# A change to a kernel

A Trainium2 kernel in Tile for eight cores. Each change is traced through the code before it is run; then its result is given, and at the end why.

## The inputs

From the reference program:

~~~python
D_MODEL = 2048
BATCH = 1
SEQ = 1024
DEPTH = 1
D_MIX = D_MODEL
CONV_K = 4
S5_WIDTH = D_MIX // 4
S5_GROUP = 16
S5_NGROUPS = S5_WIDTH // S5_GROUP
S5_STATE = 64
S5_DT_MIN = 1e-3
S5_DT_MAX = 1e-1
ML_HEADS = 4
ML_DV = 192
ML_DQK = ML_DV // 2
ML_WIDTH = ML_HEADS * ML_DV
ML_QK_DIM = ML_HEADS * ML_DQK
ML_CHUNK = 64
SSD_WIDTH = D_MIX - S5_WIDTH - ML_WIDTH
SSD_HEADDIM = 64
SSD_HEADS = SSD_WIDTH // SSD_HEADDIM
SSD_GROUPS = 4
SSD_RATIO = SSD_HEADS // SSD_GROUPS
SSD_STATE = 128
SSD_CHUNK = 128
SSD_CONV_DIM = SSD_WIDTH + 2 * SSD_GROUPS * SSD_STATE
SSD_DT_MIN = 1e-3
SSD_DT_MAX = 1e-1
IN_SIZES = (S5_WIDTH, S5_WIDTH,
            2 * ML_QK_DIM, ML_WIDTH,
            ML_HEADS, ML_HEADS, ML_WIDTH,
            ML_WIDTH,
            SSD_CONV_DIM, SSD_HEADS, SSD_WIDTH)
N_IN = sum(IN_SIZES)
DEEPNORM_ALPHA = (2.0 * DEPTH) ** 0.25
DEEPNORM_BETA = (8.0 * DEPTH) ** -0.25
EPS = 1e-5
kernel_name = 'hybrid_s5_mlstm_ssd_parallel_heads'
~~~

The reference program's inputs, by name, type and shape, before any split over the cores:

~~~text
x: bfloat16 [1, 1024, 2048]
w_in: bfloat16 [1, 2048, 6676]
w_out: bfloat16 [1, 2048, 2048]
ln_g: bfloat16 [1, 2048]
ln_b: bfloat16 [1, 2048]
s5_lambda_re: bfloat16 [1, 32, 64]
s5_lambda_im: bfloat16 [1, 32, 64]
s5_log_step: bfloat16 [1, 32]
s5_b_re: bfloat16 [1, 32, 64, 16]
s5_b_im: bfloat16 [1, 32, 64, 16]
s5_c_re: bfloat16 [1, 32, 16, 64]
s5_c_im: bfloat16 [1, 32, 16, 64]
s5_d: bfloat16 [1, 512]
s5_w_glu: bfloat16 [1, 512, 512]
s5_b_glu: bfloat16 [1, 512]
ml_conv_w: bfloat16 [1, 4, 768]
ml_conv_b: bfloat16 [1, 768]
ml_i_bias: bfloat16 [1, 4]
ml_f_bias: bfloat16 [1, 4]
ml_norm_g: bfloat16 [1, 768]
ssd_conv_w: bfloat16 [1, 4, 1792]
ssd_conv_b: bfloat16 [1, 1792]
ssd_dt_bias: bfloat16 [1, 12]
ssd_a_log: bfloat16 [1, 12]
ssd_d: bfloat16 [1, 12]
ssd_norm_g: bfloat16 [1, 768]
~~~

## The kernel

This version passes the check below. Parts that the changes do not touch are left out, as marked.

~~~python
import numpy as np
import concourse.bass as bass
from concourse import mybir
from concourse.libnrt import (PhysicalAddress, get_dma_mask_from_physical, logical_to_physical_core_id)
from concourse.kernels.custom_comms.subchip_allgather import plan as pair_plan
from concourse.kernels.custom_comms.operand import DstId, remote_transfer
A = mybir.ActivationFunctionType
OP = mybir.AluOpType
BF = mybir.dt.bfloat16
F32 = mybir.dt.float32
RG = [list(range(8))]
D = 2048
T = 1024
ALPHA = 2.0 ** 0.25
EPS = 1e-5
C_U, C_ZS5, C_Q, C_K, C_V = 0, 512, 1024, 1408, 1792
C_I, C_F, C_O, C_Z = 2560, 2564, 2568, 3336
C_X, C_B, C_C, C_DT, C_ZS = 4104, 4872, 5384, 5896, 5908
HT = 512
NH = 2
BIG = 1.0e30
MAGIC = 12582912.0
TWO_PI = 6.283185
def input_shard_spec():
    return {}
def kernel(tc, ins, outs):
# ... lines 27 to 29 left out
    half = pid % 2
    V, S, P, G, SY = nc.vector, nc.scalar, nc.tensor, nc.gpsimd, nc.sync
    ds = bass.ds
# ... lines 33 to 44 left out
    with ExitStack() as es:
        es.enter_context(nc.allow_non_contiguous_dma(reason="parameter columns"))
        es.enter_context(nc.allow_low_precision(reason="bf16 activations"))
        cp = es.enter_context(tc.tile_pool(name="cp", bufs=1))
        ep_cm = tc.tile_pool(name="ep", bufs=1, side="right")
        ep = ep_cm.__enter__()
        st = ep
        dr = es.enter_context(tc.tile_pool(name="dr", bufs=2, space=bass.MemoryType.DRAM))
        psA = es.enter_context(tc.tile_pool(name="psA", bufs=3, space=bass.MemoryType.PSUM))
        psS = es.enter_context(tc.tile_pool(name="psS", bufs=1, space=bass.MemoryType.PSUM))
        psB = es.enter_context(tc.tile_pool(name="psB", bufs=4, space=bass.MemoryType.PSUM))
        def bank(dt=F32, n=512):
            return psB.tile([128, n], dt, name="pb", tag="pb")
        xt = [cp.tile([128, 8, T], BF, name="xt%d" % i) for i in range(2)]
        def xk(k, a, b):
            return xt[k // 8][:, k % 8, a:b]
        cst = cp.tile([128, 512], F32, name="cst")
        S.dma_start(out=cst[:], in_=cdram[:])
        wBC = ep.tile([128, 16, 128], BF, name="wBC")
        wQK = ep.tile([128, 16, 96], BF, name="wQK")
        wX = ep.tile([128, 16, 103], BF, name="wX")
        wU = ep.tile([128, 16, 128], BF, name="wU")
        wT = cp.tile([128, 16, 384], BF, name="wT")
        def wload(eng, t, o, n, col, k0=0, k1=16):
            eng.dma_start(out=t[:, k0:k1, o:o + n], in_=wr[:, k0:k1, ds(col, n)])
        def xload(eng, k):
            eng.dma_start_transpose(out=xt[k // 8][:, k % 8:k % 8 + 1, :], in_=x[:, k * 128:(k + 1) * 128])
# ... lines 72 to 88 left out
        NI = 17
        iot = st.tile([128, NI], F32, name="iot")
        G.iota(iot[:, 0:8], pattern=[[-1, 8]], base=7, channel_multiplier=0, allow_small_or_imprecise_dtypes=True)
        G.iota(iot[:, 8:17], pattern=[[1, 9]], base=0, channel_multiplier=0, allow_small_or_imprecise_dtypes=True)
        iok = st.tile([128, 129], F32, name="iok")
        G.iota(iok[:], pattern=[[1, 129]], base=0, channel_multiplier=0, allow_small_or_imprecise_dtypes=True)
        identf, trif, negm, onesf = cst[:, 0:128], cst[:, 128:256], cst[:, 256:384], cst[:, 384:512]
        identb = cp.tile([128, 128], BF, name="identb")
        V.tensor_copy(out=identb[:], in_=identf)
        NPAR = 64
        pbs, pars = [], []
        for i in range(4):
            pbi = st.tile([128, NPAR], BF, name="pb16%d" % i)
            V.memset(pbi[:], 0.0)
            pbs.append(pbi)
            pars.append(cp.tile([128, NPAR], F32, name="par%d" % i))
        def sect(c):
            return 0 if c < 25 else (1 if c < 34 else (2 if c < 40 else 3))
        def cload(p0, n, col, ap, eng=None):
            (eng or G).dma_start(out=pbs[sect(col)][p0:p0 + n, col:col + ap.shape[-1]], in_=ap)
        def conv_load(p0, n, col, wname, bname, c0):
            cload(p0, n, col, ins[wname][0][:, ds(c0, n)].rearrange("k c -> c k"))
        PLR, PLI, PST, PSD, PBG, PGM, PGS = 34, 36, 38, 40, 44, 48, 54
# ... lines 112 to 119 left out
        sB = st.tile([128, 2, 2, 16], BF, name="sB")
        for ri, nm in ((0, "s5_b_re"), (1, "s5_b_im")):
            G.dma_start(out=sB[:, ri], in_=ins[nm][0][ds(pid * 4, 4)].rearrange("(a g) p c -> (g p) a c", a=2))
        sC = st.tile([64, 2, 2, 64], BF, name="sC")
# ... lines 124 to 127 left out
        PQ, PK, PX, PB, PC = 0, 5, 10, 15, 20
        convb = {"Q": [(0, 96, "ml_conv_b", half * 384 + head * 96)],
                 "X": [(0, 64, "ssd_conv_b", ssd_main), (64, 96, "ssd_conv_b", ssd_shr)]}
        browB = ep.tile([1, 128], BF, name="browB")
        G.dma_start(out=browB[:], in_=ins["ssd_conv_b"][:, ds(half * 512 + head * 128 + 768, 128)])
        browQ = {}
        for nm, n in (("Q", 96), ("X", 96)):
            dg = ep.tile([128, 4, n], BF, name="dg" + nm)
# ... lines 136 to 142 left out
        conv_load(64, 32, PX, "ssd_conv_w", "ssd_conv_b", ssd_shr)
        def bload(col, ap):
            n = ap.shape[-1]
            G.dma_start(out=pbs[sect(col)][:, col:col + n], in_=ap.partition_broadcast(128))
        PI, PA, PD, PS = 25, 29, 31, 33
# ... lines 148 to 158 left out
        def pc(c, n=1, p=128):
            return pars[sect(c)][0:p, c:c + n]
        V.tensor_copy(out=pars[2][:], in_=pbs[2][:])
        V.tensor_scalar(out=pars[0][:, 0:25], in0=pbs[0][:, 0:25], scalar1=0.5, scalar2=None, op0=OP.mult)
        step = st.tile([128, 2], F32, name="step")
        S.activation(out=step[:], in_=pc(PST, 2), func=A.Exp)
        sre = st.tile([128, 2], F32, name="sre")
        V.tensor_mul(out=sre[:], in0=pc(PLR, 2), in1=step[:])
        sim = st.tile([128, 2], F32, name="sim")
        V.tensor_mul(out=sim[:], in0=pc(PLI, 2), in1=step[:])
        def frac(out, in_, off=0.0):
            t = st.tile(list(in_.shape), F32, name="frt", tag="frt%d" % (in_.free_size()))
            if off:
                V.tensor_scalar(out=out, in0=in_, scalar1=off, scalar2=None, op0=OP.add)
                in_ = out
            V.tensor_scalar(out=t[:], in0=in_, scalar1=MAGIC, scalar2=MAGIC, op0=OP.add, op1=OP.subtract)
            V.tensor_tensor(out=out, in0=in_, in1=t[:], op=OP.subtract)
        turn = st.tile([128, 2], F32, name="turn")
        V.tensor_scalar(out=turn[:], in0=sim[:], scalar1=float(1.0 / (2 * np.pi)), scalar2=None, op0=OP.mult)
        frac(turn[:], turn[:])
        ang = st.tile([128, 2, NI], F32, name="ang")
        V.tensor_tensor(out=ang[:], in0=iot[:].unsqueeze(1).to_broadcast([128, 2, NI]),
                        in1=turn[:].unsqueeze(2).to_broadcast([128, 2, NI]), op=OP.mult)
        frac(ang[:], ang[:])
        mag = st.tile([128, 2, NI], F32, name="mag")
        V.tensor_tensor(out=mag[:], in0=iot[:].unsqueeze(1).to_broadcast([128, 2, NI]),
                        in1=sre[:].unsqueeze(2).to_broadcast([128, 2, NI]), op=OP.mult)
        S.activation(out=mag[:], in_=mag[:], func=A.Exp)
        r8 = cp.tile([128, 2], F32, name="r8")
        S.activation(out=r8[:], in_=sre[:], func=A.Exp, scale=8.0)
        t8 = st.tile([128, 2], F32, name="t8")
        V.tensor_scalar(out=t8[:], in0=turn[:], scalar1=8.0, scalar2=None, op0=OP.mult)
        frac(t8[:], t8[:])
        angk = st.tile([128, 2, 129], F32, name="angk")
        V.tensor_tensor(out=angk[:], in0=iok[:].unsqueeze(1).to_broadcast([128, 2, 129]),
                        in1=t8[:].unsqueeze(2).to_broadcast([128, 2, 129]), op=OP.mult)
        frac(angk[:], angk[:])
        angc = st.tile([128, 2, NI], F32, name="angc")
        frac(angc[:], ang[:], 0.25)
        angkc = st.tile([128, 2, 129], F32, name="angkc")
        frac(angkc[:], angk[:], 0.25)
        pw = st.tile([128, 2, 2, NI], F32, name="pw")
        S.activation(out=pw[:, 0], in_=angc[:], func=A.Sin, scale=TWO_PI)
        S.activation(out=pw[:, 1], in_=ang[:], func=A.Sin, scale=TWO_PI)
        cosk = cp.tile([128, 2, 129], F32, name="cosk")
        S.activation(out=cosk[:], in_=angkc[:], func=A.Sin, scale=TWO_PI)
        sink = cp.tile([128, 2, 3, 129], F32, name="sink")
        last_sin = S.activation(out=sink[:, :, 0], in_=angk[:], func=A.Sin, scale=TWO_PI)
        V.tensor_scalar(out=sink[:, :, 1], in0=sink[:, :, 0], scalar1=-1.0, scalar2=None, op0=OP.mult)
# ... lines 208 to 210 left out
        q1 = st.tile([128, 8, 2], F32, name="q1")
        lr, li = pc(PLR, 2), pc(PLI, 2)
        V.tensor_scalar(out=q1[:, 0], in0=pw[:, 0, :, 9], scalar1=-1.0, scalar2=None, op0=OP.add)
        lbi = pw[:, 1, :, 9]
        V.tensor_mul(out=q1[:, 1], in0=lr, in1=lr)
        V.tensor_mul(out=q1[:, 2], in0=li, in1=li)
        V.tensor_add(out=q1[:, 1], in0=q1[:, 1], in1=q1[:, 2])
        V.reciprocal(out=q1[:, 1], in_=q1[:, 1])
        V.tensor_mul(out=q1[:, 2], in0=q1[:, 0], in1=lr)
        V.tensor_mul(out=q1[:, 3], in0=lbi, in1=li)
        V.tensor_add(out=q1[:, 2], in0=q1[:, 2], in1=q1[:, 3])
        V.tensor_mul(out=q1[:, 2], in0=q1[:, 2], in1=q1[:, 1])
        V.tensor_mul(out=q1[:, 3], in0=lbi, in1=lr)
        V.tensor_mul(out=q1[:, 4], in0=q1[:, 0], in1=li)
        V.tensor_sub(out=q1[:, 3], in0=q1[:, 3], in1=q1[:, 4])
        V.tensor_mul(out=q1[:, 3], in0=q1[:, 3], in1=q1[:, 1])
        qr = q1[:, 2].unsqueeze(2).to_broadcast([128, 2, 16])
        qi = q1[:, 3].unsqueeze(2).to_broadcast([128, 2, 16])
        bb = st.tile([128, 2, 2, 16], F32, name="bb")
        bt = st.tile([128, 2, 16], F32, name="bt")
        V.tensor_mul(out=bb[:, 0], in0=sB[:, 0], in1=qr)
        V.tensor_mul(out=bt[:], in0=sB[:, 1], in1=qi)
        V.tensor_sub(out=bb[:, 0], in0=bb[:, 0], in1=bt[:])
        bt2 = st.tile([128, 2, 16], F32, name="bt2")
        V.tensor_mul(out=bb[:, 1], in0=sB[:, 0], in1=qi)
        V.tensor_mul(out=bt2[:], in0=sB[:, 1], in1=qr)
        V.tensor_add(out=bb[:, 1], in0=bb[:, 1], in1=bt2[:])
        cT = st.tile([128, 2, 2, 16], F32, name="cT")
# ... lines 239 to 245 left out
        Bp = st.tile([128, 2, 2, 240], BF, name="Bp")
        V.memset(Bp[:], 0.0)
        CPz = st.tile([128, 2, 2, 256], BF, name="CPz")
# ... lines 249 to 251 left out
        VT = st.tile([128, 2, 2, 128], BF, name="VT")
        ta = st.tile([128, 9, 16], F32, name="ta")
        tb = st.tile([128, 9, 16], F32, name="tb")
        for pr in range(2):
            def pwb(ri, lo, n):
                return pw[:, ri, pr, lo:lo + n].unsqueeze(2).to_broadcast([128, n, 16])
            def mb(t, ri, n):
                return t[:, ri, pr].unsqueeze(1).to_broadcast([128, n, 16])
# ... lines 260 to 273 left out
        CPO = cp.tile([128, 2, 4, 128], BF, name="CPO")
# ... lines 275 to 278 left out
        Vs = cp.tile([128, 2, 2, 128], BF, name="Vs")
# ... lines 280 to 284 left out
        Tg = cp.tile([128, 4, 128], BF, name="Tg")
        hd = st.tile([128, 4], F32, name="hd")
        V.tensor_scalar(out=hd[:], in0=pbs[3][:, PSD:PSD + 4], scalar1=0.5, scalar2=None, op0=OP.mult)
# ... lines 288 to 297 left out
        Mext = cp.tile([128, 1 + T], F32, name="Mext")
        V.memset(Mext[:, 0:1], 0.0)
        Fc = cp.tile([128, 9], F32, name="Fc")
        V.memset(Fc[:, 0:1], 0.0)
        zcol = cp.tile([128, 1], F32, name="zcol")
        V.memset(zcol[:], 0.0)
        wO = cp.tile([128, 16, 1024], BF, name="wO")
        wG = cp.tile([128, 4, 512], BF, name="wG")
        wor = ins["w_out"][0].rearrange("(k p) n -> p k n", p=128)
        def proj_ch(wt, m, h, pool=None):
            ps = psA.tile([128, HT], F32, name="pa", tag="pa") if pool is None else pool.tile([128, HT], F32, name="s5p", tag="s5p")
            for k in range(16):
                P.matmul(out=ps[0:m, :], lhsT=wt[:, k, 0:m], rhs=xk(k, h * HT, (h + 1) * HT),
                         start=(k == 0), stop=(k == 15))
            return ps
        def pair_gather(cx, i, dst, src):
            for arm in tc.SwitchCoreId([mybir.EngineType.Pool], n=128):
                me = pair_plan(2, 0)[arm.pa.phys]
                trs = []
                for w in me.writes:
                    pa = PhysicalAddress.from_phys(w.dst)
                    trs.append(remote_transfer(dst_ids=[DstId(rid=pa.rid, pnc=pa.pnc)], dma_engine_mask=w.engines,
                                               remote_sem=cx.sems[i].sem, src=src[:], dst=dst[:, me.rank]))
                cx.remote_dma_fused(trs)
            cx.wait_inc(cx.sems[i], 16, acquire=[dst[:]])
        cin, dgs = {}, {}
        onesb = ep.tile([1, HT], BF, name="onesb")
        V.memset(onesb[:], 1.0)
        V.tensor_scalar(out=browB[:], in0=browB[:], scalar1=0.5, scalar2=None, op0=OP.mult)
        for nm, n, pcol in (("B", 128, PB), ("Q", 96, PQ), ("X", 96, PX)):
            kk_ = n if n == 128 else n + 1
            t = ep.tile([128, 3 + T], BF, name="cin" + nm)
            V.memset(t[:, 0:3], 0.0)
            dg = browQ[nm] if n < 128 else ep.tile([128, 4, n], BF, name="dg" + nm)
# ... lines 332 to 338 left out
        def conv_silu(nm, ps, pcol, h, out):
            t, n, kk_ = cin[nm]
            o = h * HT
            with tc.issue_after(last_sin.ins):
                S.activation(out=t[0:n, 3 + o:3 + o + HT], in_=ps[0:n, :], func=A.Copy)
            pcv = bank()
            for kk in range(4):
                ke = kk_ if kk == 3 else n
                P.matmul(out=pcv[0:n, :], lhsT=dgs[nm][0:ke, kk], rhs=t[0:ke, o + kk:o + kk + HT], start=(kk == 0),
                         stop=(kk == 3 and n < 128))
            if n == 128:
                P.matmul(out=pcv[:], lhsT=browB[:], rhs=onesb[:], start=False, stop=True)
            th = ep.tile([128, HT], BF, name="th", tag="th", bufs=2)
            S.activation(out=th[0:n, :], in_=pcv[0:n, :], func=A.Tanh)
            V.scalar_tensor_tensor(out=out, in0=th[0:n, :], scalar=1.0, in1=pcv[0:n, :], op0=OP.add, op1=OP.mult)
        pr2 = [cp.tile([128, 2, T], BF, name="pr2%d" % h) for h in range(2)]
        xs_ = []
        for h in range(NH):
            xsnd = ep.tile([128, T], BF, name="xsnd%d" % h)
# ... lines 358 to 363 left out
        with tc.collective(replica_groups=RG, shared_outs=[pr2[0][:], pr2[1][:]], sems=3) as cx:
            passed = cx.remote_sem_update_broadcast(cx.sems[2]).ins
            for h in range(NH):
                if h:
                    conv_silu("B", psb[h], PB, h, xs_[h][:, 0:HT])
                conv_silu("Q", psq[h], PQ, h, xs_[h][0:96, HT:T])
                pair_gather(cx, h, pr2[h], xs_[h])
            cx.wait_inc(cx.sems[2], passed.remote_sem_inc(), acquire_for_writing=[pr2[0][:]])
        G.tensor_copy(out=wG[0:1, 0, 0:1], in_=pr2[1][0:1, 0, 0:1])
        SY.dma_start(out=wG[:], in_=ins["s5_w_glu"][0].rearrange("(k p) n -> p k n", p=128))
        for kk in range(8):
            G.tensor_copy(out=wO[0:1, 2 * kk, 0:1], in_=pr2[1][0:1, 0, 0:1])
            SY.dma_start(out=wO[:, 2 * kk:2 * kk + 2], in_=wor[:, 2 * kk:2 * kk + 2, ds(half * 1024, 1024)])
        Bc = [pr2[h][:, 0, 0:HT] for h in range(2)]
        Cc = [pr2[h][:, 1, 0:HT] for h in range(2)]
        qc = [pr2[h][0:96, 0, HT:T] for h in range(2)]
        kc = [pr2[h][0:96, 1, HT:T] for h in range(2)]
        xc = cp.tile([128, T], BF, name="xc")
        gt = cp.tile([128, 8, 4], F32, name="gt")
        for h in range(NH):
            psx = proj_ch(wX, 103, h)
            grow = ep.tile([7, HT], F32, name="grow", tag="y2")
            S.activation(out=grow[:], in_=psx[96:103, :], func=A.Copy)
            conv_silu("X", psx, PX, h, xc[0:96, h * HT:(h + 1) * HT])
            pgt = bank(F32, 28)
            for c in range(4):
                P.transpose(out=pgt[:, 7 * c:7 * c + 7], in_=grow[:, c * 128:(c + 1) * 128], identity=identf[0:7, 0:7])
            pgv = pgt[:].rearrange("p (c g) -> p c g", c=4)
            gts = gt[:, 4 * h:4 * h + 4]
            V.tensor_copy(out=gts[:, :, 0:1], in_=pgv[:, :, 0:1])
            V.tensor_scalar(out=gts[:, :, 1:2], in0=pgv[:, :, 4:5], scalar1=-1.0, scalar2=None, op0=OP.mult)
            V.tensor_copy(out=gts[:, :, 2:3], in_=pgv[:, :, ds(half + 5, 1)])
            V.tensor_copy(out=gts[:, :, 3:4], in_=pgv[:, :, ds((half + 1) % 2 + 5, 1)])
        V.tensor_copy(out=pars[1][:], in_=pbs[1][:])
        gsgn = cp.tile([128, 4], F32, name="gsgn")
        V.memset(gsgn[:], 1.0)
        V.memset(gsgn[:, 1:2], -1.0)
        gbias = cp.tile([128, 4], F32, name="gbias")
        V.tensor_mul(out=gbias[:], in0=pc(PI, 4), in1=gsgn[:])
        gcoef = cp.tile([128, 3], F32, name="gcoef")
        V.memset(gcoef[:], -1.0)
        aexp = st.tile([128, 2], F32, name="aexp")
        S.activation(out=aexp[:], in_=pc(PA, 2), func=A.Exp)
        V.tensor_scalar(out=gcoef[:, 1:3], in0=aexp[:], scalar1=-1.0, scalar2=None, op0=OP.mult)
        V.tensor_add(out=gt[:], in0=gt[:], in1=gbias[:].unsqueeze(1).to_broadcast([128, 8, 4]))
        ga = ep.tile([128, 8, 3], F32, name="ga")
        S.activation(out=ga[:], in_=gt[:, :, 1:4], func=A.Abs)
        S.activation(out=ga[:], in_=ga[:], func=A.Exp, scale=-1.0)
        S.activation(out=ga[:], in_=ga[:], func=A.Ln, bias=1.0)
        sp = cp.tile([128, 8, 3], F32, name="sp")
        V.scalar_tensor_tensor(out=sp[:], in0=gt[:, :, 1:4], scalar=0.0, in1=ga[:], op0=OP.max, op1=OP.add)
        vals = ep.tile([128, 8, 3], F32, name="vals")
        V.tensor_mul(out=vals[:], in0=sp[:], in1=gcoef[:].unsqueeze(1).to_broadcast([128, 8, 3]))
        pg = bank(F32, 48)
        vf = vals[:].rearrange("p a b -> p (a b)")
        P.matmul(out=pg[:, 0:24], lhsT=trif, rhs=vf, start=True, stop=True)
        P.matmul(out=pg[:, 24:48], lhsT=onesf, rhs=vf, start=True, stop=True)
        cum = cp.tile([128, 16, 3], F32, name="cum")
        V.tensor_copy(out=cum[:].rearrange("p a b -> p (a b)"), in_=pg[:])
        cw, tot = cum[:, 0:8], cum[:, 8:16]
        V.tensor_tensor_scan(out=Fc[:, 1:9], data0=tot[:, :, 0], data1=zcol[:].to_broadcast([128, 8]), initial=0.0,
                             op0=OP.add, op1=OP.add)
        Ft = cp.tile([128, 8], F32, name="Ft")
        V.tensor_add(out=Ft[:], in0=cw[:, :, 0], in1=Fc[:, 0:8])
        bj = cp.tile([128, 8], F32, name="bj")
        V.tensor_sub(out=bj[:], in0=gt[:, :, 0], in1=Ft[:])
        SC = float(96 ** -0.5)
        lnsc = cp.tile([128, 1], F32, name="lnsc")
        V.memset(lnsc[:], float(np.log(96 ** -0.5)))
        Dm, Ct, qt = [], [], []
        diagD = cp.tile([96, 96], BF, name="diagD")
        V.tensor_scalar(out=diagD[:, 0:64], in0=identf[0:96, 0:64], scalar1=pc(PD, 1, 96), scalar2=None, op0=OP.mult)
        V.tensor_scalar(out=diagD[:, 64:96], in0=identf[0:96, 64:96], scalar1=pc(PD + 1, 1, 96), scalar2=None, op0=OP.mult)
        ex = cp.tile([128, 8, 8], F32, name="ex")
        sc3 = cp.tile([128, 8, 2, 3], F32, name="sc3")
        V.tensor_copy(out=sc3[:, :, 0, 0:2], in_=sp[:, :, 1:2].to_broadcast([128, 8, 2]))
        V.tensor_copy(out=sc3[:, :, 0, 2:3], in_=sp[:, :, 2:3])
        def dmats(h):
            c0 = 4 * h
            pbb = bank()
            pam = bank()
            pas = bank()
            for c in range(4):
                P.transpose(out=pbb[:, c * 128:(c + 1) * 128], in_=bj[:, c0 + c:c0 + c + 1].to_broadcast([128, 128]), identity=identf)
                P.transpose(out=pam[:, c * 128:(c + 1) * 128], in_=cw[:, c0 + c, 1:2].to_broadcast([128, 128]), identity=identf)
                P.transpose(out=pas[:, c * 128:(c + 1) * 128], in_=cw[:, c0 + c, 2:3].to_broadcast([128, 128]), identity=identf)
            Ms = Mext[:, 1 + h * HT:1 + (h + 1) * HT]
            V.tensor_tensor_scan(out=Ms, data0=pbb[:], data1=zcol[:].to_broadcast([128, HT]),
                                 initial=Mext[:, h * HT:h * HT + 1], op0=OP.max, op1=OP.max)
            D_ = cp.tile([128, 3, 4, 128], BF, name="Dm%d" % h)
            for e_, (src, col, sc_) in enumerate(((Ms, bj, -1.0), (pam[:], cw[:, :, 1], 1.0), (pas[:], cw[:, :, 2], 1.0))):
                Em = cp.tile([128, 4, 128], F32, name="Em", tag="Em", bufs=2)
                for c in range(4):
                    V.scalar_tensor_tensor(out=Em[:, c], in0=src[:, c * 128:(c + 1) * 128], scalar=col[:, c0 + c:c0 + c + 1],
                                           in1=negm, op0=OP.subtract, op1=(OP.subtract if e_ == 0 else OP.add))
                S.activation(out=D_[:, e_], in_=Em[:], func=A.Exp, scale=sc_, **({} if e_ else {"bias": lnsc[:, 0:1]}))
            Dm.append(D_)
            C_ = cp.tile([128, 2, HT], BF, name="Ct%d" % h)
            S.activation(out=C_[:, 0], in_=pam[:], func=A.Exp)
            S.activation(out=C_[:, 1], in_=pas[:], func=A.Exp)
            V.tensor_mul(out=C_[:], in0=C_[:], in1=Cc[h].unsqueeze(1).to_broadcast([128, 2, HT]))
            Ct.append(C_)
            q_ = cp.tile([96, HT], BF, name="qt%d" % h)
            for c in range(4):
                S.activation(out=q_[:, c * 128:(c + 1) * 128], in_=Ms[0:96, c * 128:(c + 1) * 128], func=A.Exp, scale=-1.0,
                             bias=Mext[0:96, (c0 + c) * 128:(c0 + c) * 128 + 1])
            V.scalar_tensor_tensor(out=q_[:], in0=qc[h], scalar=SC, in1=q_[:], op0=OP.mult, op1=OP.mult)
            qt.append(q_)
            pm = bank(F32, 4)
            for c in range(4):
                P.matmul(out=pm[:, c:c + 1], lhsT=Ms[:, c * 128:(c + 1) * 128], rhs=identf[:, 0:1], start=True, stop=True)
            V.scalar_tensor_tensor(out=ex[:, 7, c0:c0 + 4], in0=pm[:], scalar=-1.0, in1=Ft[:, c0:c0 + 4], op0=OP.mult, op1=OP.subtract)
            Mse = Mext[:, h * HT:h * HT + HT].rearrange("p (c t) -> p c t", t=128)[:, :, 0]
            Mee = Mext[:, 1 + h * HT:1 + h * HT + HT].rearrange("p (c t) -> p c t", t=128)[:, :, 127]
            V.tensor_sub(out=ex[:, 0, c0:c0 + 4], in0=bj[:, c0:c0 + 4], in1=Mee)
            V.tensor_sub(out=ex[:, 1, c0:c0 + 4], in0=Mse, in1=Mee)
            V.tensor_sub(out=ex[:, 2:4, c0:c0 + 4], in0=tot[:, c0:c0 + 4, 1].unsqueeze(1).to_broadcast([128, 2, 4]), in1=cw[:, c0:c0 + 4, 1].unsqueeze(1).to_broadcast([128, 2, 4]))
            V.tensor_sub(out=ex[:, 4, c0:c0 + 4], in0=tot[:, c0:c0 + 4, 2], in1=cw[:, c0:c0 + 4, 2])
            V.tensor_copy(out=ex[:, 5:7, c0:c0 + 4], in_=tot[:, c0:c0 + 4, 1:3].rearrange("p c b -> p b c"))
            S.activation(out=ex[:, 0:8, c0:c0 + 4], in_=ex[:, 0:8, c0:c0 + 4], func=A.Exp)
            V.tensor_mul(out=sc3[:, c0:c0 + 4, 1], in0=sc3[:, c0:c0 + 4, 0], in1=ex[:, 2:5, c0:c0 + 4].rearrange("p b c -> p c b"))
        def s5core():
            wsc = ep.tile([128, 2, 2, 129], F32, name="wsc")
            V.memset(wsc[:, :, :, 0:1], 0.0)
            pv = psS.tile([128, 512], F32, name="s5p", tag="s5p")
            for pr in range(2):
                for ri in range(2):
                    for g2 in range(2):
                        P.matmul(out=pv[64 * g2:64 * g2 + 64, (pr * 2 + ri) * 128:(pr * 2 + ri + 1) * 128],
                                 lhsT=Vs[:, ri, pr, 64 * g2:64 * g2 + 64], rhs=U[:, 2 * pr + g2, :], start=True, stop=True)
            pvv = pv[:].rearrange("p (a r k) -> p a r k", a=2, r=2)
            m1 = ep.tile([128, 2, 2, 128], F32, name="m1", tag="m1")
            m2 = ep.tile([128, 2, 2, 128], F32, name="m2", tag="m2")
            V.tensor_mul(out=m1[:], in0=pvv, in1=cosk[:, :, 1:129].unsqueeze(2).to_broadcast([128, 2, 2, 128]))
            for ri in range(2):
                V.tensor_mul(out=m2[:, :, ri], in0=pvv[:, :, 1 - ri], in1=sink[:, :, ri, 1:129])
            V.tensor_add(out=m1[:], in0=m1[:], in1=m2[:])
            for pr in range(2):
                for ri in range(2):
                    V.tensor_tensor_scan(out=wsc[:, pr, ri, 1:129], data0=r8[:, pr:pr + 1].to_broadcast([128, 128]),
                                         data1=m1[:, pr, ri], initial=wsc[:, pr, ri, 0:1], op0=OP.mult, op1=OP.add)
            n1 = ep.tile([128, 2, 2, 128], F32, name="n1", tag="m1")
            n2 = ep.tile([128, 2, 2, 128], F32, name="n2", tag="m2")
            wv = wsc[:, :, :, 0:128]
            V.tensor_mul(out=n1[:], in0=wv, in1=cosk[:, :, 0:128].unsqueeze(2).to_broadcast([128, 2, 2, 128]))
            for ri in range(2):
                V.tensor_mul(out=n2[:, :, ri], in0=wv[:, :, 1 - ri], in1=sink[:, :, 1 + ri, 0:128])
            sst = ep.tile([128, 2, 2, 128], BF, name="sst")
            V.tensor_add(out=sst[:], in0=n1[:], in1=n2[:])
            py = psS.tile([128, 512], F32, name="s5p", tag="s5p")
            for g in range(4):
                o_ = py[:, g * 128:(g + 1) * 128]
                P.matmul(out=o_, lhsT=Tg[:, g], rhs=U[:, g, :], start=True, stop=False)
                for ri in range(2):
                    P.matmul(out=o_, lhsT=CPO[:, ri, g], rhs=sst[:, g // 2, ri, :], start=False, stop=(ri == 1))
            y2 = ep.tile([128, 512], F32, name="y2", tag="y2")
            S.activation(out=y2[:], in_=py[:], func=A.Square)
            V.tensor_scalar(out=y2[:], in0=y2[:], scalar1=0.17886, scalar2=1.0, op0=OP.mult, op1=OP.add)
            V.tensor_mul(out=y2[:], in0=y2[:], in1=py[:])
            S.activation(out=y2[:], in_=y2[:], func=A.Tanh, scale=1.5957691216057308)
            gy = ep.tile([128, 512], BF, name="gy")
            V.scalar_tensor_tensor(out=gy[:], in0=y2[:], scalar=1.0, in1=py[:], op0=OP.add, op1=OP.mult)
            gd = dr.tile([8, 16, 4, 128], BF, name="gd", tag="gd")
            SY.dma_start(out=gd[:].rearrange("i c g k -> (i c) g k"), in_=gy[:].rearrange("p (g k) -> p g k", g=4))
            gT = ep.tile([64, 8, 128], BF, name="gT")
            for g in range(4):
                SY.dma_start(out=gT[16 * g:16 * g + 16], in_=gd[:, :, g, :].rearrange("i c k -> c i k"))
            for h in range(NH):
                gv = gT[:, :, h * 64:(h + 1) * 64].rearrange("p i (c k) -> p c k i", c=4)
                for two in range(2):
                    S.activation(out=snd5[0:64, :, two, h].rearrange("p c (k i) -> p c k i", i=8), in_=gv, func=A.Copy)
        rcv0 = cp.tile([128, 8, 196], BF, name="rcv0")
        Cst, Cstb, Sst, Sstb = {}, {}, {}, {}
        snd = [cp.tile([128, 4, 2, 196], BF, name="snd%d" % h) for h in range(2)]
        vzg = {}
        def tproj(h):
            c0 = 4 * h
            v1 = cp.tile([128, 4, 97], BF, name="v1", tag="v1", bufs=2)
            G.memset(v1[:, :, 96:97], 1.0)
            zg = cp.tile([128, 4, 192], BF, name="zg", tag="zg", bufs=2)
            Gm = cp.tile([128, 4, 96], BF, name="Gm", tag="Gm", bufs=2)
            for c in range(4):
                pt = psA.tile([128, HT], F32, name="pa", tag="pa")
                t0 = (c0 + c) * 128
                for k in range(16):
                    P.matmul(out=pt[:, 0:384], lhsT=xk(k, t0, t0 + 128), rhs=wT[:, k, :], start=(k == 0), stop=(k == 15))
                tht = cp.tile([128, 288], BF, name="tht", tag="tht", bufs=2)
                S.activation(out=v1[:, c, 0:96], in_=pt[:, 0:96], func=A.Copy)
                S.activation(out=tht[:], in_=pt[:, 96:384], func=A.Tanh, scale=0.5)
                V.scalar_tensor_tensor(out=zg[:, c], in0=tht[:, 96:288], scalar=1.0, in1=pt[:, 192:384],
                                       op0=OP.add, op1=OP.mult)
                V.scalar_tensor_tensor(out=Gm[:, c], in0=tht[:, 0:96], scalar=1.0, in1=zg[:, c, 0:96], op0=OP.add, op1=OP.mult)
            vzg[h] = (v1, zg, Gm)
        def chunks(h, anchor=None):
            ssq4 = cp.tile([128, 4, 2], F32, name="ssq4", tag="ssq4", bufs=2)
            for c in range(4):
                if anchor is not None and c > 0:
                    with tc.issue_after(anchor.ins):
                        chunk(h, c, ssq4)
                else:
                    chunk(h, c, ssq4)
            for two in range(2):
                V.tensor_copy(out=snd[h][:, :, two, 192:194], in_=ssq4[:])
                V.tensor_tensor(out=snd[h][:, :, two, 194:196], in0=ssq4[:], in1=snd[h][:, :, two, 192:194], op=OP.subtract)
        def chunk(h, c, ssq4):
            c0 = 4 * h
            v1, zg, Gm = vzg[h]
            if True:
# ... lines 572 to 578 left out
                Btm = cp.tile([128, 128], BF, name="Btm", tag="Btm", bufs=2)
                S.activation(out=Btm[:], in_=pt[:, 0:128], func=A.Copy)
                ktm = cp.tile([128, 96], BF, name="ktm", tag="ktm", bufs=2)
                S.activation(out=ktm[:], in_=pt[:, 128:224], func=A.Copy, scale=ex[:, 0, cc:cc + 1])
                x3 = cp.tile([128, 2, 96], BF, name="x3", tag="x3", bufs=2)
# ... lines 584 to 590 left out
                Pd = cp.tile([128, 3, 128], BF, name="Pd", tag="Pd", bufs=2)
# ... lines 592 to 604 left out
                rd = cp.tile([128, 2], F32, name="rd", tag="rd", bufs=2)
# ... lines 606 to 611 left out
                junk = cp.tile([128, 96], BF, name="junk", tag="junk", bufs=2)
                S.activation(out=junk[:], in_=ph[:, 0:96], func=A.Square, scale=rd[:, 1:2], accum_out=ssq4[:, c, 0:1])
                junk2 = cp.tile([128, 96], BF, name="junk2", tag="junk2", bufs=2)
                S.activation(out=junk2[:], in_=ysd, func=A.Square, accum_out=ssq4[:, c, 1:2])
                if cc < 7:
                    Cst[cc + 1] = cp.tile([96, 97], F32, name="Cst", tag="Cst", bufs=2)
                    Sst[cc + 1] = cp.tile([128, 96], F32, name="Sst", tag="Sst", bufs=2)
                    Cstb[cc + 1] = cp.tile([96, 97], BF, name="Cstb", tag="Cstb", bufs=2)
                    Sstb[cc + 1] = cp.tile([128, 96], BF, name="Sstb", tag="Sstb", bufs=2)
                    pst = bank(F32, 256)
                    P.matmul(out=pst[:, 0:96], lhsT=Btm[:], rhs=x3[:, 1], start=True, stop=True)
                    P.matmul(out=pst[0:96, 128:225], lhsT=ktm[:], rhs=v1[:, c], start=True, stop=True)
                    if cc == 0:
                        V.tensor_copy(out=Sst[1][:], in_=pst[:, 0:96])
                        V.tensor_copy(out=Cst[1][:], in_=pst[0:96, 128:225])
                    else:
                        for hh, sl in ((0, slice(0, 64)), (1, slice(64, 96))):
                            V.scalar_tensor_tensor(out=Sst[cc + 1][:, sl], in0=Sst[cc][:, sl], scalar=ex[:, 5 + hh, cc:cc + 1],
                                                   in1=pst[:, sl], op0=OP.mult, op1=OP.add)
                        V.scalar_tensor_tensor(out=Cst[cc + 1][:], in0=Cst[cc][:], scalar=ex[0:96, 1, cc:cc + 1],
                                               in1=pst[0:96, 128:225], op0=OP.mult, op1=OP.add)
                    S.activation(out=Sstb[cc + 1][:], in_=Sst[cc + 1][:], func=A.Copy)
                    S.activation(out=Cstb[cc + 1][:], in_=Cst[cc + 1][:], func=A.Copy)
        dmats(0)
        snd5 = cp.tile([128, 4, 2, 2, 128], BF, name="snd5")
        upm = ep.tile([64, 8, 128], BF, name="upm", tag="m2")
        thz = ep.tile([128, T], BF, name="thz", tag="m1")
        for h in range(NH):
            psu = proj_ch(wU, 128, h)
            S.activation(out=upm[:, :, h * 64:(h + 1) * 64], in_=psu[0:64, :].rearrange("p (k j) -> p j k", j=8), func=A.Copy)
            S.activation(out=thz[64:128, h * HT:(h + 1) * HT], in_=psu[64:128, :], func=A.Tanh, scale=0.5)
            zv = thz[64:128, h * HT:(h + 1) * HT]
            V.scalar_tensor_tensor(out=zv, in0=zv, scalar=1.0, in1=psu[64:128, :], op0=OP.add, op1=OP.mult)
            G.tensor_scalar(out=snd5[64:128, :, :, h], in0=zv.rearrange("p (c t) -> p c t", c=4).unsqueeze(2).to_broadcast([64, 4, 2, 128]), scalar1=0.25, scalar2=None, op0=OP.mult)
        ud = dr.tile([8, 16, 4, 128], BF, name="ud", tag="ud")
        for g in range(4):
            SY.dma_start(out=ud[:, :, g, :].rearrange("j c k -> c j k"), in_=upm[16 * g:16 * g + 16])
        U = ep.tile([128, 4, 128], BF, name="U")
        SY.dma_start(out=U[:], in_=ud[:].rearrange("j c g k -> (j c) g k"))
        tproj(0)
        for t_, c_, n_, nm_ in ((pbs[3], PBG, 4, "s5_b_glu"), (pbs[3], PGM, 6, "ml_norm_g"), (pbs[3], PGS, 6, "ssd_norm_g")):
            SY.dma_start(out=t_[:, c_:c_ + n_], in_=ins[nm_][0].rearrange("(m p) -> p m", p=128))
        chunks(0)
        with tc.collective(replica_groups=RG, shared_outs=[rcv0[:]], sems=1) as c0_:
# ... lines 656 to 658 left out
        s5core()
        dmats(1)
        tproj(1)
        ep_cm.__exit__(None, None, None)
        lt = es.enter_context(tc.tile_pool(name="lt", bufs=1, side="right", reuse_waits="tile"))
        rcv = [rcv0, lt.tile([128, 8, 196], BF, name="rcv1")]
        rcv5 = lt.tile([128, 8, 256], BF, name="rcv5")
        mvr = [lt.tile([128, 8, 2], F32, name="mvr%d" % h) for h in range(2)]
        mix5 = lt.tile([128, 4, 2, 128], BF, name="mix5")
        lng = lt.tile([128, 1024], BF, name="lng")
        lnb = lt.tile([128, 1024], BF, name="lnb")
        xres = [lt.tile([128, 1024], BF, name="xres%d" % h) for h in range(2)]
        def rsqrt(x_, n):
            y = lt.tile([128, n], F32, name="rsy", tag="rsy%d" % n, bufs=2)
            t_ = lt.tile([128, n], F32, name="rst", tag="rst%d" % n, bufs=2)
            I32 = mybir.dt.int32
            V.tensor_scalar(out=t_[:].bitcast(I32), in0=x_.bitcast(I32), scalar1=1, scalar2=None, op0=OP.arith_shift_right)
            V.tensor_scalar(out=y[:].bitcast(I32), in0=t_[:].bitcast(I32), scalar1=-1.0, scalar2=1597463007.0, op0=OP.mult, op1=OP.add)
            for it in range(3):
                V.scalar_tensor_tensor(out=t_[:], in0=x_, scalar=-0.5, in1=y[:], op0=OP.mult, op1=OP.mult)
                V.tensor_mul(out=t_[:], in0=t_[:], in1=y[:])
                V.scalar_tensor_tensor(out=(x_ if it == 2 else y[:]), in0=t_[:], scalar=1.5, in1=y[:], op0=OP.add, op1=OP.mult)
        def to_first(sem, dst, src):
            for arm in tc.SwitchCoreId([mybir.EngineType.Pool], n=512):
                rank = arm.logical % 8
                first = arm.logical - rank
                def phys(r):
                    return logical_to_physical_core_id(first + r, arm.node_id_4)
                pa = PhysicalAddress.from_phys(phys(0))
                masks = [get_dma_mask_from_physical(phys(r), phys(0)) for r in range(8)]
                cx.remote_dma(dst[:, rank], src, remote_sem=sem, pid=pa.pnc, routing_id=pa.rid, dma_engine_mask=masks[rank])
                if rank == 0:
                    cx.wait_inc(sem, sum(bin(m).count("1") for m in masks), acquire=[dst])
        def exchange5():
            n5 = cx.remote_dma_broadcast_einops(rcv5[:], snd5[:].rearrange("p c b h f -> p (c b) (h f)"), remote_sem=cx.sems[2],
                                                rearrange="R p S f -> S p R f")
            cx.wait_inc(cx.sems[2], n5, acquire=[rcv5[:]])
        def glu():
            gpk = lt.tile([128, 4, 256], BF, name="gpk")
            zpk = lt.tile([128, 4, 256], BF, name="zpk")
# ... lines 699 to 703 left out
            for m in range(4):
# ... lines 705 to 707 left out
                tg = lt.tile([128, 256], BF, name="tg", tag="tg", bufs=2)
                S.activation(out=tg[:], in_=pt[:], func=A.Tanh, scale=0.5, bias=bgh[:, m:m + 1])
                V.scalar_tensor_tensor(out=mix5[:, m].rearrange("p h t -> p (h t)"), in0=tg[:], scalar=1.0, in1=zpk[:, m], op0=OP.add, op1=OP.mult)
        def exchange(h):
            n1_ = cx.remote_dma_broadcast_einops(rcv[h][:], snd[h][:].rearrange("p c b f -> p (c b) f"), remote_sem=cx.sems[h],
                                                 rearrange="R p S f -> S p R f")
            cx.wait_inc(cx.sems[h], n1_, acquire=[rcv[h][:]])
        mixs = {}
        anchors = {}
        def front(h):
            mix = lt.tile([128, 12, 128], BF, name="mix", tag="mix", bufs=2)
            ssv = lt.tile([128, 8, 2], F32, name="ssv", tag="ssv")
            rc = rcv[h]
            V.tensor_add(out=ssv[:], in0=rc[:, :, 192:194], in1=rc[:, :, 194:196])
            nr = lt.tile([128, 8], F32, name="nr", tag="nr")
# ... lines 723 to 728 left out
            mn = lt.tile([128, 12, 128], BF, name="mn", tag="mn")
# ... lines 730 to 737 left out
            for q in range(3):
                pt = bank(BF, 512) if h else psA.tile([128, 512], BF, name="pa", tag="pa")
# ... lines 740 to 749 left out
        def back_ml(h):
            mix = mixs[h]
            po = [psA.tile([128, 512], F32, name="pa", tag="pa") for _ in range(2)]
            pos[h] = po
            for k in range(4, 16):
                for n in range(2):
                    P.matmul(out=po[n][:], lhsT=mix[:, k - 4], rhs=wO[:, k, n * 512:(n + 1) * 512], start=(k == 4), stop=False)
        def back(h):
# ... lines 758 to 761 left out
            res = lt.tile([128, 1024], F32, name="res", tag="res")
            bst = lt.tile([128, 2, 6], F32, name="bst", tag="bst")
# ... lines 764 to 767 left out
            mv = lt.tile([128, 2], F32, name="mv%d" % h)
# ... lines 769 to 771 left out
            st4 = lt.tile([128, 8], F32, name="st4", tag="st4")
# ... lines 773 to 781 left out
            nb = lt.tile([128, 2, 512], BF, name="nb%d" % h)
            nm = lt.tile([128, 2, 512], BF, name="nm", tag="nm")
# ... lines 784 to 800 left out
        V.tensor_copy(out=pars[3][:], in_=pbs[3][:])
        V.tensor_scalar(out=pars[3][:, PGM:PGM + 6], in0=pars[3][:, PGM:PGM + 6], scalar1=0.25, scalar2=None, op0=OP.mult)
        bgh = cp.tile([128, 4], F32, name="bgh")
        V.tensor_scalar(out=bgh[:], in0=pc(PBG, 4), scalar1=0.5, scalar2=None, op0=OP.mult)
# ... lines 805 to 821 left out
~~~

## The check

Each version is built for the chip and then run in the instruction-level simulator with its race detector on. The run must end, and the outputs must be finite and agree with the reference within bounds. A version can fail by a data race, a semaphore race, a deadlock, NaN or inf, wrong values, a read of memory that it has not written, or a refusal by the build. The simulator fills memory that was never written with NaN and refuses most reads of bytes that still belong to an earlier tile. Tile gives a tile its slot at its first write; tiles of one tag take their slots in the order in which the code first writes them, while other ready work may be reordered; a deadlock over slots is found when the kernel is built.

## Change 1, to the kernel above

~~~diff
--- before.py
+++ after.py
@@ -380,20 +380,6 @@
         kc = [pr2[h][0:96, 1, HT:T] for h in range(2)]
         xc = cp.tile([128, T], BF, name="xc")
         gt = cp.tile([128, 8, 4], F32, name="gt")
-        for h in range(NH):
-            psx = proj_ch(wX, 103, h)
-            grow = ep.tile([7, HT], F32, name="grow", tag="y2")
-            S.activation(out=grow[:], in_=psx[96:103, :], func=A.Copy)
-            conv_silu("X", psx, PX, h, xc[0:96, h * HT:(h + 1) * HT])
-            pgt = bank(F32, 28)
-            for c in range(4):
-                P.transpose(out=pgt[:, 7 * c:7 * c + 7], in_=grow[:, c * 128:(c + 1) * 128], identity=identf[0:7, 0:7])
-            pgv = pgt[:].rearrange("p (c g) -> p c g", c=4)
-            gts = gt[:, 4 * h:4 * h + 4]
-            V.tensor_copy(out=gts[:, :, 0:1], in_=pgv[:, :, 0:1])
-            V.tensor_scalar(out=gts[:, :, 1:2], in0=pgv[:, :, 4:5], scalar1=-1.0, scalar2=None, op0=OP.mult)
-            V.tensor_copy(out=gts[:, :, 2:3], in_=pgv[:, :, ds(half + 5, 1)])
-            V.tensor_copy(out=gts[:, :, 3:4], in_=pgv[:, :, ds((half + 1) % 2 + 5, 1)])
         V.tensor_copy(out=pars[1][:], in_=pbs[1][:])
         gsgn = cp.tile([128, 4], F32, name="gsgn")
         V.memset(gsgn[:], 1.0)
@@ -405,28 +391,49 @@
         aexp = st.tile([128, 2], F32, name="aexp")
         S.activation(out=aexp[:], in_=pc(PA, 2), func=A.Exp)
         V.tensor_scalar(out=gcoef[:, 1:3], in0=aexp[:], scalar1=-1.0, scalar2=None, op0=OP.mult)
-        V.tensor_add(out=gt[:], in0=gt[:], in1=gbias[:].unsqueeze(1).to_broadcast([128, 8, 4]))
-        ga = ep.tile([128, 8, 3], F32, name="ga")
-        S.activation(out=ga[:], in_=gt[:, :, 1:4], func=A.Abs)
-        S.activation(out=ga[:], in_=ga[:], func=A.Exp, scale=-1.0)
-        S.activation(out=ga[:], in_=ga[:], func=A.Ln, bias=1.0)
         sp = cp.tile([128, 8, 3], F32, name="sp")
-        V.scalar_tensor_tensor(out=sp[:], in0=gt[:, :, 1:4], scalar=0.0, in1=ga[:], op0=OP.max, op1=OP.add)
-        vals = ep.tile([128, 8, 3], F32, name="vals")
-        V.tensor_mul(out=vals[:], in0=sp[:], in1=gcoef[:].unsqueeze(1).to_broadcast([128, 8, 3]))
-        pg = bank(F32, 48)
-        vf = vals[:].rearrange("p a b -> p (a b)")
-        P.matmul(out=pg[:, 0:24], lhsT=trif, rhs=vf, start=True, stop=True)
-        P.matmul(out=pg[:, 24:48], lhsT=onesf, rhs=vf, start=True, stop=True)
         cum = cp.tile([128, 16, 3], F32, name="cum")
-        V.tensor_copy(out=cum[:].rearrange("p a b -> p (a b)"), in_=pg[:])
+        ncw = cp.tile([128, 8, 3], F32, name="ncw")
         cw, tot = cum[:, 0:8], cum[:, 8:16]
-        V.tensor_tensor_scan(out=Fc[:, 1:9], data0=tot[:, :, 0], data1=zcol[:].to_broadcast([128, 8]), initial=0.0,
-                             op0=OP.add, op1=OP.add)
         Ft = cp.tile([128, 8], F32, name="Ft")
-        V.tensor_add(out=Ft[:], in0=cw[:, :, 0], in1=Fc[:, 0:8])
         bj = cp.tile([128, 8], F32, name="bj")
-        V.tensor_sub(out=bj[:], in0=gt[:, :, 0], in1=Ft[:])
+        sc3 = cp.tile([128, 8, 2, 3], F32, name="sc3")
+        def xproj(h):
+            psx = proj_ch(wX, 103, h)
+            grow = ep.tile([7, HT], F32, name="grow", tag="y2")
+            S.activation(out=grow[:], in_=psx[96:103, :], func=A.Copy)
+            pgt = bank(F32, 28)
+            for c in range(4):
+                P.transpose(out=pgt[:, 7 * c:7 * c + 7], in_=grow[:, c * 128:(c + 1) * 128], identity=identf[0:7, 0:7])
+            pgv = pgt[:].rearrange("p (c g) -> p c g", c=4)
+            hc = slice(4 * h, 4 * h + 4)
+            gts = gt[:, hc]
+            V.tensor_copy(out=gts[:, :, 0:1], in_=pgv[:, :, 0:1])
+            V.tensor_scalar(out=gts[:, :, 1:2], in0=pgv[:, :, 4:5], scalar1=-1.0, scalar2=None, op0=OP.mult)
+            V.tensor_copy(out=gts[:, :, 2:3], in_=pgv[:, :, ds(half + 5, 1)])
+            V.tensor_copy(out=gts[:, :, 3:4], in_=pgv[:, :, ds((half + 1) % 2 + 5, 1)])
+            V.tensor_add(out=gts, in0=gts, in1=gbias[:].unsqueeze(1).to_broadcast([128, 4, 4]))
+            ga = ep.tile([128, 4, 3], F32, name="ga", tag="ga", bufs=2)
+            S.activation(out=ga[:], in_=gts[:, :, 1:4], func=A.Abs)
+            S.activation(out=ga[:], in_=ga[:], func=A.Exp, scale=-1.0)
+            S.activation(out=ga[:], in_=ga[:], func=A.Ln, bias=1.0)
+            V.scalar_tensor_tensor(out=sp[:, hc], in0=gts[:, :, 1:4], scalar=0.0, in1=ga[:], op0=OP.max, op1=OP.add)
+            vals = ep.tile([128, 4, 3], F32, name="vals", tag="vals", bufs=2)
+            V.tensor_mul(out=vals[:], in0=sp[:, hc], in1=gcoef[:].unsqueeze(1).to_broadcast([128, 4, 3]))
+            pg = bank(F32, 24)
+            vf = vals[:].rearrange("p a b -> p (a b)")
+            P.matmul(out=pg[:, 0:12], lhsT=trif, rhs=vf, start=True, stop=True)
+            P.matmul(out=pg[:, 12:24], lhsT=onesf, rhs=vf, start=True, stop=True)
+            V.tensor_copy(out=cum[:].rearrange("p (two a) b -> p two (a b)", two=2)[:, :, 12 * h:12 * h + 12],
+                          in_=pg[:].rearrange("p (two f) -> p two f", two=2))
+            V.tensor_tensor_scan(out=Fc[:, 1 + 4 * h:5 + 4 * h], data0=tot[:, hc, 0], data1=zcol[:].to_broadcast([128, 4]),
+                                 initial=Fc[:, 4 * h:4 * h + 1], op0=OP.add, op1=OP.add)
+            V.tensor_add(out=Ft[:, hc], in0=cw[:, hc, 0], in1=Fc[:, 4 * h:4 * h + 4])
+            V.tensor_sub(out=bj[:, hc], in0=gt[:, hc, 0], in1=Ft[:, hc])
+            V.tensor_scalar(out=ncw[:, hc], in0=cw[:, hc], scalar1=-1.0, scalar2=None, op0=OP.mult)
+            V.tensor_copy(out=sc3[:, hc, 0, 0:2], in_=sp[:, hc, 1:2].to_broadcast([128, 4, 2]))
+            V.tensor_copy(out=sc3[:, hc, 0, 2:3], in_=sp[:, hc, 2:3])
+            conv_silu("X", psx, PX, h, xc[0:96, h * HT:(h + 1) * HT])
         SC = float(96 ** -0.5)
         lnsc = cp.tile([128, 1], F32, name="lnsc")
         V.memset(lnsc[:], float(np.log(96 ** -0.5)))
@@ -435,9 +442,8 @@
         V.tensor_scalar(out=diagD[:, 0:64], in0=identf[0:96, 0:64], scalar1=pc(PD, 1, 96), scalar2=None, op0=OP.mult)
         V.tensor_scalar(out=diagD[:, 64:96], in0=identf[0:96, 64:96], scalar1=pc(PD + 1, 1, 96), scalar2=None, op0=OP.mult)
         ex = cp.tile([128, 8, 8], F32, name="ex")
-        sc3 = cp.tile([128, 8, 2, 3], F32, name="sc3")
-        V.tensor_copy(out=sc3[:, :, 0, 0:2], in_=sp[:, :, 1:2].to_broadcast([128, 8, 2]))
-        V.tensor_copy(out=sc3[:, :, 0, 2:3], in_=sp[:, :, 2:3])
+        negb = cp.tile([128, 128], BF, name="negb")
+        V.tensor_copy(out=negb[:], in_=negm)
         def dmats(h):
             c0 = 4 * h
             pbb = bank()
@@ -451,16 +457,19 @@
             V.tensor_tensor_scan(out=Ms, data0=pbb[:], data1=zcol[:].to_broadcast([128, HT]),
                                  initial=Mext[:, h * HT:h * HT + 1], op0=OP.max, op1=OP.max)
             D_ = cp.tile([128, 3, 4, 128], BF, name="Dm%d" % h)
-            for e_, (src, col, sc_) in enumerate(((Ms, bj, -1.0), (pam[:], cw[:, :, 1], 1.0), (pas[:], cw[:, :, 2], 1.0))):
-                Em = cp.tile([128, 4, 128], F32, name="Em", tag="Em", bufs=2)
-                for c in range(4):
-                    V.scalar_tensor_tensor(out=Em[:, c], in0=src[:, c * 128:(c + 1) * 128], scalar=col[:, c0 + c:c0 + c + 1],
-                                           in1=negm, op0=OP.subtract, op1=(OP.subtract if e_ == 0 else OP.add))
-                S.activation(out=D_[:, e_], in_=Em[:], func=A.Exp, scale=sc_, **({} if e_ else {"bias": lnsc[:, 0:1]}))
+            Em = cp.tile([128, 4, 128], F32, name="Em", tag="Em")
+            for c in range(4):
+                V.scalar_tensor_tensor(out=Em[:, c], in0=Ms[:, c * 128:(c + 1) * 128], scalar=bj[:, c0 + c:c0 + c + 1],
+                                       in1=negm, op0=OP.subtract, op1=OP.subtract)
+            S.activation(out=D_[:, 0], in_=Em[:], func=A.Exp, scale=-1.0, bias=lnsc[:, 0:1])
             Dm.append(D_)
             C_ = cp.tile([128, 2, HT], BF, name="Ct%d" % h)
-            S.activation(out=C_[:, 0], in_=pam[:], func=A.Exp)
-            S.activation(out=C_[:, 1], in_=pas[:], func=A.Exp)
+            for e_, pa_ in ((1, pam), (2, pas)):
+                S.activation(out=C_[:, e_ - 1], in_=pa_[:], func=A.Exp)
+                for c in range(4):
+                    P.matmul(out=pa_[:, c * 128:(c + 1) * 128], lhsT=identb[:], rhs=negb[:], start=False, stop=True, skip_group_check=True)
+                for c in range(4):
+                    S.activation(out=D_[:, e_, c], in_=pa_[:, c * 128:(c + 1) * 128], func=A.Exp, bias=ncw[:, c0 + c, e_:e_ + 1])
             V.tensor_mul(out=C_[:], in0=C_[:], in1=Cc[h].unsqueeze(1).to_broadcast([128, 2, HT]))
             Ct.append(C_)
             q_ = cp.tile([96, HT], BF, name="qt%d" % h)
@@ -632,7 +641,9 @@
                                                in1=pst[0:96, 128:225], op0=OP.mult, op1=OP.add)
                     S.activation(out=Sstb[cc + 1][:], in_=Sst[cc + 1][:], func=A.Copy)
                     S.activation(out=Cstb[cc + 1][:], in_=Cst[cc + 1][:], func=A.Copy)
+        xproj(0)
         dmats(0)
+        xproj(1)
         snd5 = cp.tile([128, 4, 2, 2, 128], BF, name="snd5")
         upm = ep.tile([64, 8, 128], BF, name="upm", tag="m2")
         thz = ep.tile([128, T], BF, name="thz", tag="m1")
@@ -648,6 +659,8 @@
             SY.dma_start(out=ud[:, :, g, :].rearrange("j c k -> c j k"), in_=upm[16 * g:16 * g + 16])
         U = ep.tile([128, 4, 128], BF, name="U")
         SY.dma_start(out=U[:], in_=ud[:].rearrange("j c g k -> (j c) g k"))
+        dmats(1)
+        s5core()
         tproj(0)
         for t_, c_, n_, nm_ in ((pbs[3], PBG, 4, "s5_b_glu"), (pbs[3], PGM, 6, "ml_norm_g"), (pbs[3], PGS, 6, "ssd_norm_g")):
             SY.dma_start(out=t_[:, c_:c_ + n_], in_=ins[nm_][0].rearrange("(m p) -> p m", p=128))
@@ -656,8 +669,6 @@
             n0_ = c0_.remote_dma_broadcast_einops(rcv0[:], snd[0][:].rearrange("p c b f -> p (c b) f"), remote_sem=c0_.sems[0],
                                                   rearrange="R p S f -> S p R f")
             c0_.wait_inc(c0_.sems[0], n0_, acquire=[rcv0[:]])
-        s5core()
-        dmats(1)
         tproj(1)
         ep_cm.__exit__(None, None, None)
         lt = es.enter_context(tc.tile_pool(name="lt", bufs=1, side="right", reuse_waits="tile"))
@@ -674,10 +685,10 @@
             I32 = mybir.dt.int32
             V.tensor_scalar(out=t_[:].bitcast(I32), in0=x_.bitcast(I32), scalar1=1, scalar2=None, op0=OP.arith_shift_right)
             V.tensor_scalar(out=y[:].bitcast(I32), in0=t_[:].bitcast(I32), scalar1=-1.0, scalar2=1597463007.0, op0=OP.mult, op1=OP.add)
-            for it in range(3):
+            for it in range(2):
                 V.scalar_tensor_tensor(out=t_[:], in0=x_, scalar=-0.5, in1=y[:], op0=OP.mult, op1=OP.mult)
                 V.tensor_mul(out=t_[:], in0=t_[:], in1=y[:])
-                V.scalar_tensor_tensor(out=(x_ if it == 2 else y[:]), in0=t_[:], scalar=1.5, in1=y[:], op0=OP.add, op1=OP.mult)
+                V.scalar_tensor_tensor(out=(x_ if it == 1 else y[:]), in0=t_[:], scalar=1.5, in1=y[:], op0=OP.add, op1=OP.mult)
         def to_first(sem, dst, src):
             for arm in tc.SwitchCoreId([mybir.EngineType.Pool], n=512):
                 rank = arm.logical % 8
~~~

### Trace

1. The hunks in order.
   - The `for h in range(NH)` block is removed; its work on `psx`, `grow` (tag `y2`), `pgt` and `gt` leaves that place.
   - The gate arithmetic moves into `xproj(h)`, on columns `hc`. `ncw` is new, `ga` and `vals` become 4-chunk tiles with `bufs=2`, `pg` becomes 24 wide, and `conv_silu("X")` goes last.
   - The whole-width `sc3` copies go; `negb` (bf16, 256 B) is new.
   - In `dmats`, `Em` has one slot. For `pam` and `pas` the mask is now added by PE with `start=False`, followed by four Exp activations from PSUM with bias `ncw`.
   - Calls become `xproj(0)`, `dmats(0)`, `xproj(1)`, the U projection, `dmats(1)`, `s5core()`, `tproj(0)`.
   - `rsqrt` runs two rounds.

2. Does `dmats(0)` read gate columns that only `xproj(1)` writes? With h=0, `hc` is 0:4. It reads `bj[:, 0..3]`, `cw[:, 0..3]`, `tot[:, 0:4]`, `sc3[:, 0:4, 0]`, `Ft[:, 0:4]` and `ncw[:, 0..3]`. `xproj(0)` writes each of these. The `cum` view `"p (two a) b -> p two (a b)"` gives two rows of 24; columns 0:12 take `pg[:, 0:12]` into chunks 0-3 of `cw` and `pg[:, 12:24]` into chunks 0-3 of `tot`. For h=1 the columns are 12:24, chunks 4-7. All 48 values get a writer before their read.

3. Is the split scan still the same prefix sum? For h=0 it writes `Fc[:, 1:5]` from `initial=Fc[:, 0:1]`, which is memset to 0. For h=1 it writes `Fc[:, 5:9]` from `Fc[:, 4:5]`, the last value of h=0. `Ft` uses `Fc[:, 0:4]`, then `Fc[:, 4:8]`. The sums agree.

4. Can slots form a cycle? Tag `y2` has one slot, written by `grow` 0, `grow` 1, then `y2` in `s5core`; each `grow` dies at its four transposes. Tag `m2` goes `upm`, `m2`, `n2`; `m1` goes `thz`, `m1`, `n1`. `upm` is last read by the `ud` DMAs, which precede the load of `U`. `psB` has four slots: `xproj(0)` uses `pgt`, `pg`, `pcv`; `dmats(0)` uses `pbb`, `pam`, `pas`, `pm`. `pm` takes the slot of an earlier dead bank, and none of the four needs a later tile to be released. No cycle follows.

5. Does `s5core` run before its inputs? `U` is loaded from `ud` above the call, and `snd5` has been created; the core writes partitions 0:64 and GpSimd writes 64:128. `Vs`, `CPO`, `Tg`, `cosk` and `sink` are set up earlier. That ordering holds.

6. Operands of the new PE add: `identb` and `negb` are both [128,128] bf16 in SBUF, and each output is 128 fp32 columns. `identb` comes from `identf` early, `negb` from `negm` before the first `dmats`. The product is I.T @ negb, the mask itself. The former sum was `src - col + negm`; `ncw` supplies -col as the bias. Algebra matches, provided PE adds onto the transposed data.

7. Does PE add? The data is placed by `P.transpose(out=pam[:, c * 128:(c + 1) * 128], ...)` for c=0..3, four separate TensorE writes, all in one 2 KiB bank, all on four quadrants. The Trainium skill's PSUM page states that a write with `first_mm` clears the written bits of the whole bank on those quadrants and sets only its own columns. It also says an fp32 transpose sets the bits of its outputs, and that packed transposes each carrying the flag are harmless because nothing accumulates. Here something does accumulate.

8. Run by hand, with each transpose flagged as a group of its own (no start argument is printed):
   - c=0: bits clear over 0:512, then set on 0:128.
   - c=1: cleared over 0:512, set on 128:256.
   - c=2: set on 256:384 only.
   - c=3: set on 384:512 only.
   
   The data of all four remains, so `S.activation(out=C_[:, e_ - 1], in_=pa_[:], func=A.Exp)` reads right values. Then come the mask matmuls with `start=False`. For c=0 the bits on 0:128 are clear, so the mask overwrites cw_t and sets the bits; c=1 and c=2 likewise. For c=3 the bits on 384:512 are set, so the mask adds. `skip_group_check=True` silences a check; it sets no bit.

9. Is there a line that sets the bits on 0:384 in between? Between the transposes and the mask matmuls `pam` is only read by ScalarE. The page says ScalarE and VectorE writes leave the bits alone, and reads even more so. `pm` and the transposes of `pbb` and `pas` lie in other banks. Only unflagged transposes would escape this, and the call shows no flag.

10. Consequence: for chunks 0-2 of each half, `D_[:, 1:3, c]` becomes exp(mask - cw_s) rather than exp(cw_t - cw_s + mask). `cw` is a running sum of negative terms (`gcoef` = -exp(A), times softplus), so -cw_s is positive and grows to chunk length 128. Unmasked entries come out too large by exp(-cw_t). They feed the SSD part of `Pd` (those lines are left out), hence the output. Overflow would need -cw above about 88; the parameter values are not printed, so large finite values are the likelier case.

11. Remaining places. `rsqrt` with two Newton rounds from the integer seed keeps a relative error near 5e-6, well below bf16 rounding; its last trip `it == 1` writes `x_`. `Em` with one slot: its four VectorE writes and the one Exp occur once per `dmats`, ordered by dependency. SBUF growth (mainly `ncw` 96 B and `negb` 256 B) is less than the 2048 B freed by `Em`. The added PE write to `pam` follows ScalarE's read of the same bank by a tracked dependency, so no bank conflict arises.

12. Weighing: order, slots and shapes close. The accumulation onto transposed data loses the data in three of four column blocks on every schedule, if the transposes carry the usual start flag. Wrong finite values are the forecast, with overflow as a second possibility.

Verdict before the run: it gives wrong values (chance of passing: 30 in 100).

### Result

The version produced NaN or inf.

~~~text
concourse.bass_interp.WorkerFailure: Worker process crashed during simulation: 1 (exit code 1)
Worker 1 raised bass_rust.NonfiniteError: dt.float32@pb_947_set:[[512, 128], [1, 128]]_acted has 1653 nonfinite elements, 10.089111328125%
~~~

## Trying a fix

Steps 7 to 10 found this fault. The `_acted` view `[[512, 128], [1, 128]]` of `pb_947` is one 128-column `D_` block; 1653 equals 57*58/2, matching unmasked entries of partitions 71 to 127, likely where -cw_s overflows Exp in fp32, the outcome step 10 ranked second.

~~~diff
--- before.py
+++ after.py
@@ -468,5 +468,6 @@
                 S.activation(out=C_[:, e_ - 1], in_=pa_[:], func=A.Exp)
                 for c in range(4):
-                    P.matmul(out=pa_[:, c * 128:(c + 1) * 128], lhsT=identb[:], rhs=negb[:], start=False, stop=True, skip_group_check=True)
+                    P.matmul(out=pa_[:, c * 128:(c + 1) * 128], lhsT=cw[:, c0 + c, e_:e_ + 1].to_broadcast([128, 128]), rhs=identf, start=True, stop=False)
+                    P.matmul(out=pa_[:, c * 128:(c + 1) * 128], lhsT=identb[:], rhs=negb[:], start=False, stop=True)
                 for c in range(4):
                     S.activation(out=D_[:, e_, c], in_=pa_[:, c * 128:(c + 1) * 128], func=A.Exp, bias=ncw[:, c0 + c, e_:e_ + 1])
~~~

After `pa_` has been read into `C_`, each block gets cw_t again with `start=True` and the mask directly behind it, so its bits are set when the mask adds. Clearing the rest of the bank harms no closed block; `py` in `s5core` uses the same pattern. No tile is added. Remaining risks are the mixed fp32 and bf16 group, and a second fault in the new call order or in `rsqrt` that the overflow hid. These weigh less than the closed arithmetic. Chance of passing: 80 in 100.

The patched version passed the check.

The run confirms that adding the mask behind a fresh `start=True` write of cw_t closes the fault; it does not show what flag `P.transpose` carries, and the patched version was not run on a chip. The patch cures the fault and also drops `skip_group_check=True`. It gives up reuse of the transposed data: each `dmats` call issues eight more matmuls. `rsqrt` with two rounds passed only together with the rest.

## Why change 1 failed

The rule is on the Trainium skill's PSUM page: a write without `first_mm` adds only where the written bit is set, and a `first_mm` write clears the whole bank's bits in its quadrants. The kernel before the change added the mask on VectorE, which reads the transposed data as plain values and does not depend on those bits.

On a chip (not run) the outcome turns on the flag of `P.transpose`, which is not printed: if each transpose carries `first_mm`, the page's rule clears the bits of the blocks written before it and the mask overwrites them there too; if none clears the bits, an fp32 transpose leaves its own set and the mask adds.

The trace in hindsight. Steps 7 to 9 reach the cause; step 10 misjudged its size. It wrote "Overflow would need -cw above about 88" and then "large finite values are the likelier case", with nothing to support the choice. The printed code set no limit that would rule overflow out: once cw_t is lost, `ncw` is a positive bias with no upper bound, a running sum over up to 128 steps of softplus times exp(A), and row 71 needs only about 1.23 per step. The parameter values are not printed, so the size itself could not be computed, but the two outcomes should not have been ranked against the infinity. Step 12 also put wrong values first although an overflow in `dmats` is met before any output is compared.

Step 8 rests on an assumption that it states: a start flag on each `P.transpose`, which no printed line shows. Its split, with blocks 0 to 2 lost and block 3 kept, is therefore settled neither by the message nor by the pass of the patched version, which writes all four blocks again. Steps 2, 3 and 6 hold, the last with the proviso it states, that PE adds onto the data.

To carry over. When a matmul with `start=False` is made to add onto data that earlier TensorE writes, such as packed `P.transpose` calls, left in a PSUM bank, check which columns still have their written bits, then put the surviving term alone through the following Exp and ask whether it is bounded above.
